# A change to a kernel

A Trainium2 kernel in raw Bass for eight cores. Each change is traced through the code before it is run; then its result is given, and at the end why.

## The inputs

From the reference program:

~~~python
D_MODEL = 2048
BATCH = 1
SEQ = 512
DEPTH = 1
CHUNK = 64
MIX_WIDTH = D_MODEL
HG_HEADS = 8
HG_HEAD_DIM = 128
HG_WIDTH = HG_HEADS * HG_HEAD_DIM
ATT_HEADS = 8
ATT_HEAD_DIM = 128
ATT_WIDTH = ATT_HEADS * ATT_HEAD_DIM
LEFT_CHUNKS = 8
BAND = (LEFT_CHUNKS + 1) * CHUNK
REL_CLIP = 128
D_FF = 5632
CONV_WIDTH = 3
PLE_DIM = 256
EPS = 1e-6
IN_SPLITS = (HG_WIDTH, HG_WIDTH, HG_WIDTH, HG_WIDTH, ATT_WIDTH, ATT_WIDTH, ATT_WIDTH)
IN_COLS = sum(IN_SPLITS)
kernel_name = "hybrid_hgrn2_chunkattn_convffn_ple"
_drawn_inputs = setup_inputs
def setup_inputs(seed: int = 0) -> dict:
    key = jax.random.key(seed)
    ks = jax.random.split(key, 20)
    f32 = jnp.float32
    nrm = lambda k, shape, s: jax.random.normal(k, shape, f32) * s
    return {
        "x": nrm(ks[0], (BATCH, SEQ, D_MODEL), 1.0),
        "p": nrm(ks[1], (DEPTH, BATCH, SEQ, PLE_DIM), 1.0),
        "norm_mix": 1.0 + nrm(ks[2], (DEPTH, D_MODEL), 0.02),
        "w_in": nrm(ks[3], (DEPTH, D_MODEL, IN_COLS), D_MODEL ** -0.5),
        "lb_logits": nrm(ks[4], (DEPTH + 1, HG_WIDTH), 0.5),
        "hg_norm": 1.0 + nrm(ks[5], (DEPTH, HG_HEAD_DIM), 0.02),
        "rel_bias": nrm(ks[6], (DEPTH, ATT_HEADS, 2 * REL_CLIP + 1), 0.5),
        "w_out": nrm(ks[7], (DEPTH, MIX_WIDTH, D_MODEL), MIX_WIDTH ** -0.5),
        "norm_ffn": 1.0 + nrm(ks[8], (DEPTH, D_MODEL), 0.02),
        "w_up": nrm(ks[9], (DEPTH, D_MODEL, 2 * D_FF), D_MODEL ** -0.5),
        "conv_w": nrm(ks[10], (DEPTH, CONV_WIDTH, 2 * D_FF), CONV_WIDTH ** -0.5),
        "conv_b": nrm(ks[11], (DEPTH, 2 * D_FF), 0.02),
        "w_down": nrm(ks[12], (DEPTH, D_FF, D_MODEL), D_FF ** -0.5),
        "norm_ple": 1.0 + nrm(ks[13], (DEPTH, D_MODEL), 0.02),
        "w_ple_gate": nrm(ks[14], (DEPTH, D_MODEL, D_MODEL), D_MODEL ** -0.5),
        "w_ple_proj": nrm(ks[15], (DEPTH, PLE_DIM, D_MODEL), PLE_DIM ** -0.5),
        "final_norm": 1.0 + nrm(ks[16], (D_MODEL,), 0.02),
    }
def setup_inputs(seed=0):
    import zlib
    import numpy as np
    out = dict(_drawn_inputs(seed))
    spreads = {}
    factors = {'norm_mix': 4.549,
     'hg_norm': 5.919,
     'norm_ffn': 12.469,
     'conv_b': 12.382,
     'norm_ple': 200.0,
     'final_norm': 24.528,
     'p': 8.0,
     'w_ple_gate': 8.0,
     'w_ple_proj': 8.0}
    for name, (base, spread) in spreads.items():
        noise = np.random.default_rng([zlib.crc32(name.encode()), seed]).standard_normal(out[name].shape)
        drawn = base * np.exp(spread * noise) if base else spread * noise
        out[name] = __import__('jax').numpy.asarray(drawn.astype(out[name].dtype))
    for name, factor in factors.items():
        out[name] = (out[name] * factor).astype(out[name].dtype)
    return out
~~~

## The kernel

This version passes the check below. Parts that the changes do not touch are left out, as marked.

~~~python
from contextlib import ExitStack
import concourse.bass as bass
from concourse import mybir
F32 = mybir.dt.float32
F32R = mybir.dt.float32r
U32 = mybir.dt.uint32
ALU = mybir.AluOpType
ACT = mybir.ActivationFunctionType
AX = mybir.AxisListType
CORES = 8
P = 128
S = 512
D = 2048
KT = D // P
HEADS = 8
OWN = S // CORES
HALO = 2
T = OWN + HALO
ST = S // P
HIST = S - P
Q0 = P - T
FFT = 5632 // P
# ... lines 23 to 25 left out
LEVELS = 8
GH = 4
# ... lines 28 to 42 stand in the diff
OF = []
_own = [(_kind, _c, _k) for _kind, _c in OWN_PARTS for _k in range(8)]
for (_kind, _h), _follow in zip([(_kind, _h) for _kind in "KF" for _h in range(HEADS)],
                                [(0, 0), (0, 4), (4, 0)] + [(2, 2), (3, 2), (2, 3)] * 2 + [(2, 2), (3, 2), (3, 0)] + [(0, 0)] * 4):
    for _k in range(2):
        OF.append((_kind, _h, _k))
        OF += [_own.pop(0) for _ in range(_follow[_k])]
assert not _own
for _kind, _count, _halves in [
        ("V", 4, 8),
        ("O", DC, KT // 2),
        ("U", 2 * UC, KT // 2),
        ("D", DC, FFT // 2),
        ("G", DC, KT // 2)]:
    for _c in range(_count):
        OF += [(_kind, _c, _k) for _k in range(_halves)]
        if (_kind, _c) == ("D", 0):
            OF += [("E", _e, _k) for _e in range(DC) for _k in range(PK // 2)]
FIRST, LAST = {}, {}
for _n, (_kind, _c, _) in enumerate(OF):
# ... lines 63 to 69 stand in the diff
    while left > 0:
        n += 1
# ... lines 72 to 75 left out
AQ_T = [at for kind, at, _ in OWN_TURNS if kind == "AQ"]
SC_AT, PT_AT = [], []
for _h in range(HEADS):
    SC_AT.append(max([LAST["K", _h] + 2, AQ_T[_h // GH] + 1] + [x + 2 for x in SC_AT[-1:]]))
    PT_AT.append(max([step_after(SC_AT[-1], 3.5)] + [x + 1 for x in PT_AT[-1:]]))
# ... lines 81 to 85 left out
H_SQUARED = [LAST["O", DC - 1] + 4, LAST["D", DC - 1] + 1]
H_TURN = {}
for _r, _kind in enumerate("OD"):
# ... lines 89 to 95 stand in the diff
    return ap.rearrange("p (b two m) -> p b two m", two=2, m=m)[:, :, 1, :]
def build(nc, xT, x_own, gains, w_all, lb_logits, hg_gain, bias_rows, halo_flag, conv, pT, masks, eye,
          gain_rows, outT):
    with ExitStack() as ctx:
        def sem(name):
            return ctx.enter_context(nc.semaphore(name))
        cursor = [(nc.sbuf_base + 63) // 64 * 64]
        def put(name, shape, dt=F32):
            size = 4
            for d in shape[1:]:
                size *= d
# ... lines 107 to 115 stand in the diff
        conv_c = put("conv_c", [P, 2 * FFT, 4])
        ones = put("ones", [P, P])
# ... lines 118 to 134 left out
        window_end, cursor[0] = cursor[0], window_at
        gain_row = put("gain_row", [P, D // 2])
        assert cursor[0] <= window_end
        cursor[0] = window_end
# ... lines 139 to 145 left out
        cursor[0] = score_at
        own_tok = [put(f"own_tok{i}", [P, S]) for i in range(2)]
        cursor[0] = score_at
# ... lines 149 to 154 left out
        cursor[0] = head_at
# ... lines 156 to 160 left out
        cursor[0] = score_at
        tap = [[put(f"tap{half}_{i}", [P, 4, OWN]) for i in range(3)] for half in range(2)]
# ... lines 163 to 167 left out
        assert cursor[0] <= head_end
        post_end = max(cursor[0], score_at + 2 * 4 * UW)
# ... lines 170 to 176 stand in the diff
        bias = put("bias", [P, HEADS, S])
        bias_end = cursor[0]
        cursor[0] = bias_at
# ... lines 180 to 183 left out
        cursor[0] = parts_at = bias_end - 2 * 4 * KT * T
# ... lines 185 to 187 left out
        cursor[0] = parts_at
        n_both = put("n_both", [P, KT, 2 * OWN], F32R)
# ... lines 190 to 196 stand in the diff
        xs_end = cursor[0]
        cursor[0] = xs_at
# ... lines 199 to 202 left out
        gate = put("gate", [P, HEADS, T])
        assert cursor[0] <= xs_end
# ... lines 205 to 211 stand in the diff
        f_both = put("f_both", [P, FFT, 2 * OWN], F32R)
        f_tmp = put("f_tmp", [P, 4, OWN])
        p_hi = put("p_hi", [P, PK, OWN], F32R)
        p_lo = put("p_lo", [P, PK, OWN], F32R)
        assert cursor[0] <= xs_end
        cursor[0] = out_row_at
        out_row = [put(f"out_row{c}", [P, S]) for c in range(DC - 1)]
        late_row = put("late_row", [P, D // 2])
        assert cursor[0] <= xs_end
        cursor[0] = xs_end
        a_at = cursor[0]
        a_hi = put("a_hi", [P, KT, S], F32R)
        a_lo = put("a_lo", [P, KT, S], F32R)
# ... lines 225 to 232 stand in the diff
        unit_in = [sem(f"unit_in{i}") for i in range(RING + MORE + EARLY)]
        first_in = [sem(f"first_in{i}") for i in range(4)]
# ... lines 235 to 238 left out
        h_in = sem("h_in")
        row_in = sem("row_in")
# ... lines 241 to 245 left out
        ms_done = sem("ms_done")
        root_ready = sem("root_ready")
# ... lines 248 to 254 stand in the diff
        own_turned = sem("own_turned")
        own_ready = sem("own_ready")
# ... lines 257 to 283 left out
        y_att = sem("y_att")
        yh_ready = sem("yh_ready")
        yl_ready = sem("yl_ready")
        h_ready = sem("h_ready")
# ... lines 288 to 294 left out
        n_high = sem("n_high")
        n_ready = sem("n_ready")
# ... lines 297 to 302 stand in the diff
        f_ready = sem("f_ready")
        fh_ready = sem("fh_ready")
# ... lines 305 to 310 left out
        row_moved = sem("row_moved")
        row_applied = sem("row_applied")
# ... lines 313 to 315 left out
        slot_of, load_of, before = [], [], []
        last_in = {}
        for u in range(HALVES // 2):
            later = u - MIXER // 2
            if later < 0:
                i = u % RING
            elif later < EARLY:
                i = RING + MORE + later
            else:
                i = NEXT[(later - EARLY) % (RING + MORE)]
            before.append(last_in.get(i))
            load_of.append(1 if i not in last_in else load_of[last_in[i]] + 1)
            slot_of.append(i)
            last_in[i] = u
        def landed(n):
            if n < 4:
                return first_in[n], 16
            if n >= HALVES - 2:
                return last_in_half[n - HALVES + 2], 16
            return unit_in[slot_of[n // 2]], 16 * (load_of[n // 2] - (slot_of[n // 2] < 2))
# ... lines 336 to 341 stand in the diff
        @block.sync
        def _(sp):
            def load_x(i):
                sp.dma_start(xs[:, 2 * i:2 * i + 2, :], xT[:, 2 * i:2 * i + 2, :]).then_inc(x_in[i], 16)
            def load_half(n):
                sp.dma_start(raw(n), w_all[n // 2][:, n % 2 * HW:n % 2 * HW + HW]).then_inc(landed(n)[0], 16)
# ... lines 348 to 353 left out
                load_x(i)
            load_half(2)
# ... lines 356 to 364 stand in the diff
                    sp.wait_ge(half_done, FIRST["V", 3] + 2 * ((slot_of[u] - RING) // 2) + 2)
                if u == HALVES // 2 - 1:
                    load_half(2 * u)
                    load_half(2 * u + 1)
                else:
                    sp.dma_start(ring[slot_of[u]][:], w_all[u]).then_inc(unit_in[slot_of[u]], 16)
            for i in range(DC):
                cols = slice(S * i, S * i + S)
                sp.wait_ge(*((res_act, i + 1) if i < 2 else (res_dve, i - 1)))
                sp.dma_start(outT[:, cols], h[0:OWN, cols]).then_inc(stored, 16)
            sp.wait_ge(stored, 16 * DC)
        @block.gpsimd
        def _(pool):
# ... lines 378 to 380 left out
            for i, m in enumerate(POOL_SQ):
                pool.wait_ge(x_in[m // 2], 16)
                pool.wait_ge(sq_added[0], i + 1)
                nc.gpsimd.tensor_tensor(sq[0][:], xs[:, m, :], xs[:, m, :], ALU.mult).then_inc(sq_ready[0], 1)
                pool.wait_ge(sq_ready[0], i + 1)
                nc.gpsimd.tensor_tensor(sq_sum[0][:], sq_sum[0][:], sq[0][:], ALU.add).then_inc(sq_added[0], 1)
# ... lines 387 to 397 stand in the diff
                    pool.wait_ge(conv_ready, j + 1)
                    pool.wait_ge(silu_done, c + 1)
                    if c:
                        pool.wait_ge(fl_ready, c)
                    nc.gpsimd.tensor_tensor(f_tmp[:], silu[:], t2, ALU.mult).then_inc(f_ready, 1)
# ... lines 403 to 435 stand in the diff
                    act.wait_ge(sq_added[1], i)
                nc.scalar.activation(sq[1 + i % 2][:], xs[:, m, :], ACT.Square).then_inc(sq_ready[1], 1)
            def copy_own(i, kind, c):
                act.wait_ge(half_done, LAST[kind, c] + 1)
# ... lines 440 to 443 left out
                nc.scalar.activation(own_tok[i % 2][0:T, :], bank[2 + i % 2][0:T, :], ACT.Copy,
                                     scale=tok_rstd[0:T, ST:ST + 1]).then_inc(own_copied, 1)
            def take_own(i, kind, c):
                act.wait_ge(own_turned, i + 1)
                src = bank[6 + i % 2][:, 0:GH * T].rearrange("p (h t) -> p h t", t=T)
                if kind == "AQ":
                    inst = nc.scalar.activation(aq[:, GH * c:GH * c + GH, :], src, ACT.Copy)
                elif kind == "RQ":
                    act.wait_ge(q_zeroed, 1)
                    inst = nc.scalar.activation(qg[c][:].rearrange("p (h t) -> p h t", t=P)[:, :, Q0:P], src, ACT.Silu)
                else:
                    inst = nc.scalar.activation(gate[:, GH * c:GH * c + GH, :], src, ACT.Silu)
                inst.then_inc(own_ready, 1)
# ... lines 457 to 461 left out
            def copy_prob(hd):
                act.wait_ge(pt_done, hd + 1)
                nc.scalar.activation(prob_t[:, hd, :, :].rearrange("p j t -> p (j t)"), bank[5][:, 0:ST * T],
                                     ACT.Copy).then_inc(pt_copied, 1)
            def sigmoids(hd):
# ... lines 467 to 470 left out
                nc.scalar.activation(k_sig[:], f_pre[:], ACT.Sigmoid, scale=-1.0).then_inc(f_sigs, 1)
            def copy_values(c):
                if c:
                    act.wait_ge(mix_done, c)
                for j in (0, 2):
                    act.wait_ge(iv_done, (ST - 1) * c + j + 1)
                    nc.scalar.activation(iv[:, j, :], bank[j][:], ACT.Copy,
                                         scale=tok_rstd[:, j:j + 1]).then_inc(iv_act, 1)
            def copy_hist(g):
                act.wait_ge(hist_done, g + 1)
                for i in range(2):
                    nc.scalar.activation(
                        inter[:, GH * g + 2 * i:GH * g + 2 * i + 2, :, :].rearrange("p h j t -> p (h j t)"),
                        bank[4 + i][:, 0:2 * (ST - 1) * T], ACT.Copy).then_inc(hist_copied, 1)
# ... lines 485 to 487 left out
            def root_o(g):
                act.wait_ge(hg_ms, g + 1)
                nc.scalar.activation(o_rs[:, 0:GH * T], bank[7][:, 0:GH * T], ACT.Sqrt, bias=eps[:],
                                     scale=1.0 / P).then_inc(hg_root, 1)
            def copy_att(c):
# ... lines 493 to 496 left out
                nc.scalar.activation(dst[:, :, OWN:T], src[:, :, 0:HALO], ACT.Copy).then_inc(y_att, 1)
            def y_high(i):
                act.wait_ge(*((y_ready, i + 1) if i < 2 else (y_att, i - 1)))
                nc.scalar.activation(y_hi[:, GH * i:GH * i + GH, :], y[:, GH * i:GH * i + GH, :],
                                     ACT.Copy).then_inc(yh_ready, 1)
            def square_h(r, c, tokens):
                act.wait_ge(h_ready, DC * r + c + 1)
                nc.scalar.activation(h_sq[0:tokens, :], h[0:tokens, S * c:S * c + S], ACT.Square,
                                     accum_out=ssq[0:tokens, r, c:c + 1]).then_inc(h_squared, 1)
            def root_h(r, tokens):
                act.wait_ge(h_summed, r + 1)
                nc.scalar.activation(h_root[0:tokens, r:r + 1], ss[0:tokens, r:r + 1], ACT.Sqrt, bias=eps[0:tokens, :],
                                     scale=1.0 / D).then_inc(root_ready, 1)
            def stream_high(r, c):
                act.wait_ge(nf_ready, DC * r + c + 1)
                tiles = slice(4 * c, 4 * c + 4)
                dst = n_both[:, tiles, 0:OWN] if r else n_hi[:, tiles, :]
                nc.scalar.activation(dst, n_f[:, tiles, 0:OWN if r else T], ACT.Copy).then_inc(n_high, 1)
            def copy_u(j):
                act.wait_ge(half_done, LAST["U", j] + 1)
                if j >= 2:
                    act.wait_ge(u_turned, j - 1)
                if j == 0:
# ... lines 520 to 525 stand in the diff
                    act.wait_ge(f_ready, c)
                nc.scalar.activation(silu[:], tap[0][2][:], ACT.Silu).then_inc(silu_done, 1)
            def f_high(c):
                act.wait_ge(f_ready, c + 1)
                nc.scalar.activation(f_both[:, 4 * c:4 * c + 4, 0:OWN], f_tmp[:], ACT.Copy).then_inc(fh_ready, 1)
            def upper_gate(c):
                act.wait_ge(half_done, LAST["G", c] + 1)
                if c >= 2:
                    act.wait_ge(h_ready, 2 * DC + c - 1)
                nc.scalar.activation(g_sig[c % 2][0:OWN, :], bank[4 + c][OWN:2 * OWN, :], ACT.Copy).then_inc(gu_ready, 1)
            def sigmoid_gate(c):
# ... lines 537 to 542 left out
                else:
                    act.wait_ge(half_done, HALVES)
                    act.wait_ge(h_ready, 2 * DC + c - 1)
                    src = bank[4 + c][0:OWN, :]
                nc.scalar.activation(sig, src, ACT.Sigmoid, scale=h_rstd[0:OWN, 1:2]).then_inc(gs_ready, 1)
# ... lines 548 to 551 left out
            for m in range(KT):
                if m % 2 == 0:
                    act.wait_ge(x_in[m // 2], 16)
                nc.scalar.activation(a_hi[:, m, :], xs[:, m, :], ACT.Copy,
                                     scale=gain[:, 0, m:m + 1]).then_inc(nh_ready, 1)
# ... lines 557 to 572 left out
            act.dma_start(bias[0:T], bias_rows).then_inc(const_in, 16)
            act.dma_start(conv_c[:], conv).then_inc(const_in, 16)
# ... lines 575 to 578 left out
            nc.scalar.activation(root[:], bank[7][:], ACT.Sqrt, bias=eps[:], scale=1.0 / D)
            nc.scalar.activation(tok_root[:, 0:ST], bank[6][:, 0:2 * ST].rearrange("p (j two) -> p j two", two=2)[:, :, 0],
                                 ACT.Sqrt, bias=eps[:], scale=1.0 / D)
            nc.scalar.activation(tok_root[0:T, ST:ST + 1], bank[6][0:T, 2 * ST:2 * ST + 1],
                                 ACT.Sqrt, bias=eps[0:T, :], scale=1.0 / D).then_inc(root_ready, 1)
            for n in range(1, HALVES + 5):
# ... lines 585 to 590 left out
                for c in range(DC - 1):
                    if n == LAST["G", c] + 1:
# ... lines 593 to 599 stand in the diff
                    nc.scalar.activation(lb[:, 1:3, :], lb[:, 1:3, :], ACT.Exp).then_inc(lb_exp, 1)
                for i, (kind, at, c) in enumerate(OWN_TURNS):
                    if n == at + 1:
# ... lines 603 to 610 left out
                for g in range(2):
# ... lines 612 to 616 left out
                        root_o(g)
                    if n == REC_AT[g] + 3:
                        y_high(g)
                    if n == ATT_AT[g] + 1:
                        copy_att(g)
                        y_high(2 + g)
                if n == MIXER:
                    act.wait_ge(lo_ready, MIXER + 2)
                    act.dma_start(h[0:T, :], x_own).then_inc(h_in, 16)
                if n == FIRST["V", 2]:
                    act.wait_ge(tile_read, 2 * HEADS)
                    act.wait_ge(lvl_masked, 2 * LEVELS)
                    act.dma_start(gain_row[:], gain_rows).then_inc(row_in, 16)
                for c in range(DC):
                    if n == LAST["O", c] + 1:
                        square_h(0, c, T)
                    if n == LAST["D", c] + 1:
                        square_h(1, c, OWN)
                for r in range(2):
                    if n == H_SQUARED[r] + 2:
                        root_h(r, (T, OWN)[r])
# ... lines 638 to 646 stand in the diff
                for c in range(DC):
                    if n == LAST["G", c] + (3 if c < DC - 1 else 1):
                        sigmoid_gate(c)
                    if n == LAST["G", c] + (7 if c < DC - 1 else 4):
# ... lines 651 to 654 left out
            for c in range(2):
                cols = slice(S * c, S * c + S)
                act.wait_ge(h_factored, 3)
                act.wait_ge(row_applied, c + 1)
                nc.scalar.activation(h[0:OWN, cols], out_row[c][0:OWN, :], ACT.Copy,
                                     scale=h_rstd[0:OWN, 2:3]).then_inc(res_act, 1)
        @block.vector
        def _(dve):
            steps = [0]
            def step(inst):
                steps[0] += 1
                inst.then_inc(dve_steps, 1)
            def settle():
# ... lines 668 to 675 stand in the diff
                nc.vector.scalar_tensor_tensor(a_lo[:, m, :], xs[:, m, :], gain[:, 0, m:m + 1],
                                               a_hi[:, m, :].bitcast(F32), ALU.mult, ALU.subtract).then_inc(nl_ready, 1)
            def lower_bounds():
                dve.wait_ge(const_in, 8 * 16)
                nc.vector.tensor_copy(halo_first[0:T, 0:HALO], ident[0:T, OWN:T])
                nc.vector.tensor_copy(halo_first[0:T, HALO:T], ident[0:T, 0:OWN]).then_inc(order_ready, 1)
                step(nc.vector.tensor_tensor(lb[:, 0, :], lbl[:, 0, :], lbl[:, 1, :], ALU.max))
                settle()
                nc.vector.tensor_tensor(lb[:, 1, :], lbl[:, 0, :], lb[:, 0, :], ALU.subtract)
                nc.vector.tensor_tensor(lb[:, 2, :], lbl[:, 1, :], lb[:, 0, :], ALU.subtract).then_inc(lb_step, 1)
                dve.wait_ge(lb_exp, 1)
                step(nc.vector.tensor_tensor(lb[:, 3, :], lb[:, 1, :], lb[:, 2, :], ALU.add))
# ... lines 688 to 694 left out
            def evac_tile(t, dst):
                dve.wait_ge(half_done, (LAST["K", t] if t < HEADS else LAST["F", t - HEADS]) + 1)
                if t > HEADS:
                    dve.wait_ge(f_prep, t - HEADS)
                nc.vector.tensor_tensor(dst[:], bank[t % 2][:], rstd[:], ALU.mult).then_inc(tile_read, 1)
# ... lines 700 to 703 left out
            def softmax(hd):
# ... lines 705 to 708 left out
                nc.vector.scalar_tensor_tensor(prob[b][0:T, :], bank[4][0:T, :], float(P) ** -0.5, bias[0:T, hd, :],
                                               ALU.mult, ALU.add).then_inc(sc_read, 1)
# ... lines 711 to 716 left out
                nc.vector.tensor_scalar(prob[b][0:T, :], prob[b][0:T, :], row_inv[0:T, b:b + 1], None,
                                        ALU.mult).then_inc(sc_prob, 1)
# ... lines 719 to 723 left out
            def decays(hd):
                g, at = hd // GH, hd % GH * P
# ... lines 726 to 735 left out
                nc.vector.scalar_tensor_tensor(k_hist[g][:, hd % GH, 1:HIST], k_sig[:, 1:HIST], rest,
                                               f_pre[:, 0:HIST - 1], ALU.mult, ALU.mult).then_inc(f_prep, 1)
            def halves(buf, m):
                return buf[:, 0:S].rearrange("p (b two m) -> p b two m", two=2, m=m)
            def level(g, lvl):
                q, k, f = qg[g], kg[g], fg[g]
                dve.wait_ge(lvl_done, LEVELS * g + lvl + 1)
                if lvl == 0:
                    dve.wait_ge(f_prep, GH * g + GH)
                    dve.wait_ge(own_ready, RQ_AT + g + 1)
                    nc.vector.tensor_tensor(q[:], q[:], f[:, 0:S], ALU.mult).then_inc(lvl_ready, 1)
# ... lines 747 to 768 left out
            def copy_values(c):
                if c:
                    dve.wait_ge(mix_done, c)
                for j in (1, 3):
                    dve.wait_ge(*((iv_done, (ST - 1) * c + j + 1) if j < ST - 1 else (half_done, LAST["V", c] + 1)))
                    nc.vector.tensor_scalar(iv[:, j, :], bank[j][:], tok_rstd[:, j:j + 1], None,
                                            ALU.mult).then_inc(iv_dve, 1)
            def gate_o(g):
                dve.wait_ge(mix_done, g + 1)
                nc.vector.scalar_tensor_tensor(
                    o_gate[:, 0:GH * T], bank[6][:, 0:GH * T], hgn[:, 0:1],
                    gate[:, GH * g:GH * g + GH, :].rearrange("p h t -> p (h t)"), ALU.mult, ALU.mult).then_inc(hg_og, 1)
            def norm_o(g):
# ... lines 782 to 788 left out
                nc.vector.tensor_tensor(dst[:, :, OWN:T], src[:, :, 0:HALO], rs[:, :, 0:HALO], ALU.mult).then_inc(y_ready, 1)
            def y_low(i):
                dve.wait_ge(yh_ready, i + 1)
                cols = slice(GH * i, GH * i + GH)
                nc.vector.tensor_tensor(y_lo[:, cols, :], y[:, cols, :], y_hi[:, cols, :].bitcast(F32),
                                        ALU.subtract).then_inc(yl_ready, 1)
            def add_out(c):
                if c == 0:
                    dve.wait_ge(h_in, 16)
                dve.wait_ge(half_done, LAST["O", c] + 1)
                cols = h[0:T, S * c:S * c + S]
                nc.vector.tensor_tensor(cols, cols, bank[c][0:T, :], ALU.add).then_inc(h_ready, 1)
            def add_down(c):
                dve.wait_ge(half_done, LAST["D", c] + 1)
                cols = h[0:OWN, S * c:S * c + S]
                step(nc.vector.tensor_tensor(cols, cols, bank[4 + c][0:OWN, :], ALU.add))
                settle()
                nc.vector.tensor_tensor(cols, cols, bank[4 + c][OWN:2 * OWN, :], ALU.add).then_inc(h_ready, 1)
            def sum_h(r):
# ... lines 808 to 813 left out
                nc.vector.tensor_reduce(ss[0:tokens, r:r + 1], src, AX.X, ALU.add).then_inc(h_summed, 1)
            def factor_h(r):
                tokens = OWN if r else T
                dve.wait_ge(root_ready, r + 2)
                inst = nc.vector.reciprocal(h_rstd[0:tokens, r:r + 1], h_root[0:tokens, r:r + 1])
                if r == 0:
                    step(inst)
                    settle()
                    inst = nc.vector.tensor_tensor(h_rstd[0:T, 0:1], h_rstd[0:T, 0:1], flag[0:T, :], ALU.mult)
                inst.then_inc(h_factored, 1)
            def stream_gain(r, c):
# ... lines 825 to 829 left out
                if r == 0:
                    nc.vector.tensor_tensor(dst[:, :, 0:HALO], src[:, :, OWN:T], g.to_broadcast([P, 4, HALO]), ALU.mult)
                    nc.vector.tensor_tensor(dst[:, :, HALO:T], src[:, :, 0:OWN], g.to_broadcast([P, 4, OWN]),
                                            ALU.mult).then_inc(nf_ready, 1)
                else:
                    nc.vector.tensor_tensor(dst[:, :, 0:OWN], src, g.to_broadcast([P, 4, OWN]), ALU.mult).then_inc(nf_ready, 1)
            def stream_low(r, c):
                dve.wait_ge(n_high, DC * r + c + 1)
                tiles = slice(4 * c, 4 * c + 4)
                hi, lo = (n_both[:, tiles, 0:OWN], n_both[:, tiles, OWN:]) if r else (n_hi[:, tiles, :], n_lo[:, tiles, :])
                nc.vector.tensor_tensor(lo, n_f[:, tiles, 0:OWN if r else T], hi.bitcast(F32), ALU.subtract).then_inc(n_ready, 1)
            def taps(j):
                c, half = divmod(j, 2)
                dve.wait_ge(u_turned, j + 1)
# ... lines 844 to 850 stand in the diff
            def sum_gate(c):
                dve.wait_ge(gu_ready, c + 1)
                sig = g_sig[c % 2][0:OWN, :]
                nc.vector.tensor_tensor(sig, sig, bank[4 + c][0:OWN, :], ALU.add).then_inc(gate_summed, 1)
            def apply_gate(c):
                dve.wait_ge(gs_ready, c + 1)
                dve.wait_ge(half_done, LAST["E", c] + 1)
                sig = g_sig[c % 2][0:OWN, :]
                step(nc.vector.tensor_tensor(sig, sig, bank[c][0:OWN, :], ALU.mult))
                settle()
                cols = h[0:OWN, S * c:S * c + S]
                nc.vector.tensor_tensor(cols, cols, sig, ALU.add).then_inc(h_ready, 1)
            nc.vector.memset(sq_sum[1][:], 0.0).then_inc(sq_added[1], 1)
            def add_square(i):
                dve.wait_ge(sq_ready[1], i + 1)
                dve.wait_ge(sq_added[1], i + 1)
                nc.vector.tensor_tensor(sq_sum[1][:], sq_sum[1][:], sq[1 + i % 2][:], ALU.add).then_inc(sq_added[1], 1)
# ... lines 868 to 880 left out
            nc.vector.tensor_tensor(sq_sum[1][:], sq_sum[1][:], sq_sum[0][:], ALU.add).then_inc(sq_added[1], 1)
# ... lines 882 to 890 left out
            for n in range(1, HALVES + 5):
# ... lines 892 to 894 left out
                for c in range(DC):
                    if n == LAST["O", c] + 1:
                        add_out(c)
                    if n == LAST["D", c] + 1:
# ... lines 899 to 905 left out
                    stream_gain(*H_TURN[n - 1])
                if n - 3 in H_TURN:
# ... lines 908 to 914 stand in the diff
                for g in range(2):
# ... lines 916 to 933 left out
                for r in range(2):
                    if n == H_SQUARED[r] + 1:
                        sum_h(r)
# ... lines 937 to 943 stand in the diff
                    nc.vector.tensor_tensor(p_lo[:], p_own[:], p_hi[:].bitcast(F32), ALU.subtract).then_inc(pl_ready, 1)
                for c in range(DC):
                    if n == LAST["G", c] + 1 and c < DC - 1:
                        sum_gate(c)
                    if n == LAST["G", c] + (5 if c < DC - 1 else 3):
# ... lines 949 to 952 left out
            cols = slice(2 * S, 3 * S)
            dve.wait_ge(row_moved, 1)
            dve.wait_ge(row_applied, 3)
            nc.vector.tensor_scalar(h[0:OWN, cols], out_row[2][0:OWN, :], h_rstd[0:OWN, 2:3], None,
                                    ALU.mult).then_inc(res_dve, 1)
            cols = slice(3 * S, 4 * S)
            nc.vector.scalar_tensor_tensor(h[0:OWN, cols], h[0:OWN, cols], h_rstd[0:OWN, 2:3], row_gain(DC - 1),
                                           ALU.mult, ALU.mult).then_inc(res_dve, 1)
        @block.tensor
# ... lines 962 to 968 stand in the diff
                if k == 0 and t >= 2:
# ... lines 970 to 998 left out
            def own_columns(n, k, out, x_hi, x_lo, t0, t1, tiles, ready=None):
                for kk in range(2):
# ... lines 1001 to 1005 left out
                    nc.tensor.matmul(out, x_lo[:, kt, t0:t1], hi, start=False, stop=False)
                    mm = nc.tensor.matmul(out, x_hi[:, kt, t0:t1], lo, start=False, stop=kt == tiles - 1)
# ... lines 1008 to 1019 left out
                return mm
# ... lines 1021 to 1028 stand in the diff
                    mm = window_values(n, i, k)
                elif kind in ("AQ", "RQ", "OG"):
# ... lines 1031 to 1038 left out
                elif kind == "U":
                    if k == 0:
                        pe.wait_ge(*((u_copied, i - 1) if i >= 2 else (h_ready, i + 1)))
                    mm = own_columns(n, k, bank[i % 2][0:T, :], n_hi, n_lo, 0, T, KT, (n_ready, 0) if i == 0 else None)
                elif kind == "D":
                    mm = paired_columns(n, k, bank[4 + i], f_both, FFT, (fl_ready, 0) if i == 0 else None)
                elif kind == "E":
# ... lines 1046 to 1051 stand in the diff
                        mm = paired_columns(n, k, bank[4 + i], n_both, KT, (n_ready, DC) if i == 0 else None)
                    else:
                        mm = own_columns(n, k, bank[4 + i][0:OWN, :], n_both[:, :, 0:OWN], n_both[:, :, OWN:], 0, OWN, KT)
                mm.then_inc(half_done, 1)
            def window_norm():
                pe.wait_ge(sq_added[1], len(ACT_SQ) + 2)
                nc.tensor.matmul(bank[7][:], ones[:], sq_sum[1][:], start=True, stop=True)
                for j in range(ST + 1):
                    cols = slice(j * P, (j + 1) * P) if j < ST else slice(S - T, S)
                    mm = nc.tensor.matmul(bank[6][0:cols.stop - cols.start, 2 * j:2 * j + 2], sq_sum[1][:, cols],
# ... lines 1062 to 1085 left out
            def level(g, lvl):
# ... lines 1087 to 1096 left out
                for c in range(GH):
                    cols = slice(c * P, (c + 1) * P)
# ... lines 1099 to 1105 left out
            def history(g):
# ... lines 1107 to 1112 left out
                for i in range(GH):
                    for j in range(ST - 1):
                        at = (i % 2 * (ST - 1) + j) * T
# ... lines 1116 to 1147 left out
            def turn_h(r, c):
                tokens = (T, OWN)[r]
                pe.wait_ge(h_ready, DC * r + c + 1)
                if r == 0 and c == 0:
                    pe.wait_ge(y_att, 2)
# ... lines 1153 to 1157 left out
            def sort_tokens():
                pe.wait_ge(h_squared, DC)
                pe.wait_ge(order_ready, 1)
                nc.tensor.matmul(bank[4][0:T, S - DC:S], halo_first[0:T, :], ssq[0:T, 0, :], start=True,
                                 stop=True).then_inc(h_sorted, 1)
# ... lines 1163 to 1168 stand in the diff
                mm.then_inc(u_turned, 1)
            for n in range(HALVES):
# ... lines 1171 to 1177 left out
                for i, (_, at, _) in enumerate(OWN_TURNS):
                    if n == at:
# ... lines 1180 to 1199 left out
def kernel(x, p, norm_mix, w_in, lb_logits, hg_norm, rel_bias, w_out, norm_ffn,
# ... lines 1201 to 1209 left out
    WIDTH = HEADS * P
    def tiles(part, hd):
        at = part * WIDTH + hd * P
# ... lines 1213 to 1254 left out
    for core in range(CORES):
# ... lines 1256 to 1278 left out
~~~

## The check

Each version is built for the chip and then run in the instruction-level simulator with its race detector on. The run must end, and the outputs must be finite and agree with the reference within bounds. A version can fail by a data race, a semaphore race, a deadlock, NaN or inf, wrong values, a read of memory that it has not written, or a refusal by the build. The simulator fills memory that was never written with NaN and refuses most reads of bytes that still belong to an earlier tile.

## Change 1, to the kernel above

~~~diff
--- before.py
+++ after.py
@@ -28,15 +28,15 @@
 POOL_SQ = list(range(0, KT, 2))
 ACT_SQ = list(range(1, KT, 2))
 SQ_AFTER = [5, 12]
-RING = 4
+RING = 5
 QUARTERS = 8
 MORE = QUARTERS + 1
-NEXT = [12, 0, 1, 4, 5, 2, 6, 7, 3, 8, 9, 10, 11]
+NEXT = [13, 1, 2, 5, 6, 3, 7, 8, 4, 9, 10, 0, 11, 12]
 EARLY = 3
 UW = 2048
 HW = UW // 2
-NSPLIT = 4
-AHEAD = NSPLIT - 1
+NHIGH = 6
+AHEAD = NHIGH - 1
 DC = D // S
 UC = FFT // 4
 OWN_PARTS = [("AQ", 0), ("AQ", 1), ("OG", 0), ("OG", 1), ("RQ", 0), ("RQ", 1)]
@@ -63,7 +63,6 @@
     FIRST.setdefault((_kind, _c), _n)
     LAST[_kind, _c] = _n
 HALVES = len(OF)
-SHARED = FIRST["E", 0]
 MIXER = FIRST["O", 0]
 def step_after(n, us):
     left = us
@@ -89,7 +88,6 @@
     for _c in range(DC):
         H_TURN[LAST[_kind, _c] + (3 if _c < DC - 1 else 2)] = (_r, _c)
 assert LEVEL_AT[0] + LEVELS <= LEVEL_AT[1] and LEVEL_AT[1] + LEVELS <= REC_AT[0]
-LOW_DVE = 3 * HW // 4
 def level_offset(m):
     return 1024 - 1024 // m
 def odd_blocks(ap, m):
@@ -107,9 +105,19 @@
             off = cursor[0]
             cursor[0] += (size + 31) // 32 * 32
             return nc.alloc_sbuf_tensor_at(name, shape, dt, offset=off)
-        ring = [put(f"ring{i}", [P, UW]) for i in range(RING)]
-        w_hi = [put(f"w_hi{i}", [P, HW], F32R) for i in range(NSPLIT)]
-        w_lo = [put(f"w_lo{i}", [P, HW], F32R) for i in range(NSPLIT)]
+        ring, low_ring = [], []
+        def put_unit(name):
+            at = cursor[0]
+            raw_unit = put(name, [P, UW])
+            cursor[0] = at
+            return raw_unit, put(f"{name}_lo", [P, UW], F32R)
+        def add_unit(name):
+            raw_unit, low_unit = put_unit(name)
+            ring.append(raw_unit)
+            low_ring.append(low_unit)
+        for i in range(RING):
+            add_unit(f"ring{i}")
+        w_hi = [put(f"w_hi{i}", [P, HW], F32R) for i in range(NHIGH)]
         tok_root = put("tok_root", [P, ST + 1])
         tok_rstd = put("tok_rstd", [P, ST + 1])
         gain = put("gain", [P, 4, KT])
@@ -170,7 +178,7 @@
         cursor[0] = score_at
         n_f = put("n_f", [P, KT, T])
         cursor[0] = score_at
-        early = [put(f"early{i}", [P, UW]) for i in range(2)]
+        early = [put_unit(f"early{i}") for i in range(2)]
         assert cursor[0] <= head_end
         cursor[0] = head_end
         bias_at = cursor[0]
@@ -190,7 +198,7 @@
         assert cursor[0] <= bias_end
         cursor[0] = parts_at - 4 * UW
         assert cursor[0] >= post_end
-        middle = put("middle", [P, UW])
+        middle = put_unit("middle")
         cursor[0] = bias_end
         xs_at = cursor[0]
         xs = put("xs", [P, KT, S])
@@ -205,7 +213,7 @@
         cursor[0] = late_at
         aq = put("aq", [P, HEADS, T])
         cursor[0] = xs_at
-        early.insert(0, put("early2", [P, UW]))
+        early.insert(0, put_unit("early2"))
         cursor[0] = xs_at
         h = put("h", [P, D])
         out_row_at = cursor[0]
@@ -225,8 +233,10 @@
         a_end = cursor[0]
         for i in range(QUARTERS):
             cursor[0] = a_at + i % 2 * (a_end - a_at) // 2 + i // 2 * 4 * UW
-            ring.append(put(f"ring{RING + i}", [P, UW]))
-        ring += [middle] + early
+            add_unit(f"ring{RING + i}")
+        for raw_unit, low_unit in [middle] + early:
+            ring.append(raw_unit)
+            low_ring.append(low_unit)
         cursor[0] = a_end
         assert cursor[0] <= nc.sbuf_usable_end, (cursor[0], nc.sbuf_usable_end)
         bank = [ctx.enter_context(nc.psum_tensor(f"bank{i}", [P, S], F32)) for i in range(8)]
@@ -248,7 +258,6 @@
         rstd_ready = sem("rstd_ready")
         hi_ready = sem("hi_ready")
         lo_ready = sem("lo_ready")
-        lo_pool = sem("lo_pool")
         half_done = sem("half_done")
         tile_read = sem("tile_read")
         own_copied = sem("own_copied")
@@ -297,6 +306,7 @@
         u_copied = sem("u_copied")
         u_turned = sem("u_turned")
         taps_ready = sem("taps_ready")
+        last_tap = sem("last_tap")
         pool_steps = sem("pool_steps")
         conv_ready = sem("conv_ready")
         silu_done = sem("silu_done")
@@ -336,6 +346,9 @@
         def raw(n):
             at = n % 2 * HW
             return ring[slot_of[n // 2]][:, at:at + HW]
+        def low_part(n):
+            at = n % 2 * HW
+            return low_ring[slot_of[n // 2]][:, at:at + HW]
         def row_gain(c):
             return (gain_row, late_row)[c // 2][0:OWN, c % 2 * S:c % 2 * S + S]
         block = ctx.enter_context(nc.Block())
@@ -356,9 +369,7 @@
             load_half(3)
             for u in range(2, HALVES // 2):
                 if before[u] is not None:
-                    sp.wait_ge(lo_ready, 2 * before[u] + 2)
-                    if 2 * before[u] >= SHARED:
-                        sp.wait_ge(lo_pool, 2 * before[u] + 2 - SHARED)
+                    sp.wait_ge(half_done, 2 * before[u] + 2)
                 elif slot_of[u] >= RING + QUARTERS:
                     sp.wait_ge(y_ready, 2)
                 elif u >= RING:
@@ -387,11 +398,9 @@
             for j in range(2 * UC):
                 c, half = divmod(j, 2)
                 t0, t1, t2 = (tap[half][i][:] for i in range(3))
-                at = 4 * j
                 pool.wait_ge(taps_ready, j + 1)
-                nc.gpsimd.tensor_tensor(t1, t1, t0, ALU.add)
-                nc.gpsimd.tensor_tensor(t2, t2, conv_c[:, at:at + 4, 3:4].to_broadcast([P, 4, OWN]),
-                                        ALU.add).then_inc(pool_steps, 1)
+                nc.gpsimd.tensor_tensor(t1, t1, t0, ALU.add).then_inc(pool_steps, 1)
+                pool.wait_ge(last_tap, j + 1)
                 pool.wait_ge(pool_steps, j + 1)
                 nc.gpsimd.tensor_tensor(t2, t2, t1, ALU.add).then_inc(conv_ready, 1)
                 if half:
@@ -403,33 +412,23 @@
                     pool.wait_ge(fh_ready, c + 1)
                     nc.gpsimd.tensor_tensor(f_both[:, 4 * c:4 * c + 4, OWN:], f_tmp[:],
                                             f_both[:, 4 * c:4 * c + 4, 0:OWN].bitcast(F32), ALU.subtract).then_inc(fl_ready, 1)
-            for n in range(SHARED, HALVES + 4):
-                if n == FIRST["G", 1]:
-                    pool.wait_ge(row_in, 16)
-                    pool.wait_ge(half_done, LAST["D", DC - 1] + 1)
-                    pool.wait_ge(lo_pool, n - SHARED)
-                    nc.gpsimd.tensor_copy(late_row[0:OWN, :], gain_row[OWN:2 * OWN, :]).then_inc(row_moved, 1)
+            pool.wait_ge(row_in, 16)
+            pool.wait_ge(half_done, LAST["D", DC - 1] + 1)
+            nc.gpsimd.tensor_copy(late_row[0:OWN, :], gain_row[OWN:2 * OWN, :]).then_inc(row_moved, 1)
+            for c in range(DC - 1):
+                cols = slice(S * c, S * c + S)
+                if c == DC - 2:
                     pool.wait_ge(row_moved, 1)
-                for c in range(DC - 1):
-                    if n == LAST["G", c] + 12:
-                        cols = slice(S * c, S * c + S)
-                        pool.wait_ge(row_in, 16)
-                        if c == DC - 2:
-                            pool.wait_ge(row_moved, 1)
-                        pool.wait_ge(h_ready, 2 * DC + c + 1)
-                        nc.gpsimd.tensor_tensor(out_row[c][0:OWN, :], h[0:OWN, cols], row_gain(c),
-                                                ALU.mult).then_inc(row_applied, 1)
-                if n < HALVES:
-                    pool.wait_ge(hi_ready, n + 1)
-                    nc.gpsimd.tensor_tensor(w_lo[n % NSPLIT][:, LOW_DVE:], raw(n)[:, LOW_DVE:],
-                                            w_hi[n % NSPLIT][:, LOW_DVE:].bitcast(F32), ALU.subtract).then_inc(lo_pool, 1)
+                pool.wait_ge(h_ready, 2 * DC + c + 1)
+                nc.gpsimd.tensor_tensor(out_row[c][0:OWN, :], h[0:OWN, cols], row_gain(c),
+                                        ALU.mult).then_inc(row_applied, 1)
         @block.scalar
         def _(act):
             def high(n):
                 act.wait_ge(*landed(n))
-                if n >= NSPLIT:
-                    act.wait_ge(half_done, n - NSPLIT + 1)
-                nc.scalar.activation(w_hi[n % NSPLIT][:], raw(n), ACT.Copy).then_inc(hi_ready, 1)
+                if n >= NHIGH:
+                    act.wait_ge(half_done, n - NHIGH + 1)
+                nc.scalar.activation(w_hi[n % NHIGH][:], raw(n), ACT.Copy).then_inc(hi_ready, 1)
             def square(m):
                 i = ACT_SQ.index(m)
                 if i >= 2:
@@ -520,6 +519,16 @@
                     act.wait_ge(h_factored, 1)
                 nc.scalar.activation(u_tok[j % 2][0:T, :], bank[j % 2][0:T, :], ACT.Copy,
                                      scale=h_rstd[0:T, 0:1]).then_inc(u_copied, 1)
+            def tap_last(j):
+                c, half = divmod(j, 2)
+                act.wait_ge(u_turned, j + 1)
+                if c:
+                    act.wait_ge(*((silu_done, c) if half == 0 else (f_ready, c)))
+                for k in range(4):
+                    at = 4 * j + k
+                    inst = nc.scalar.activation(tap[half][2][:, k, :], bank[2 + half][:, k * T + HALO:(k + 1) * T],
+                                                ACT.Identity, bias=conv_c[:, at, 3:4], scale=conv_c[:, at, 2:3])
+                inst.then_inc(last_tap, 1)
             def silu_gate(c):
                 act.wait_ge(conv_ready, 2 * c + 1)
                 if c:
@@ -593,7 +602,7 @@
                         upper_gate(c)
                 if n - 2 in H_TURN:
                     stream_high(*H_TURN[n - 2])
-                if 3 < n < HALVES - AHEAD:
+                if 6 < n + AHEAD < HALVES and n > 1:
                     high(n + AHEAD)
                 if n == LB_AT:
                     act.wait_ge(lb_step, 1)
@@ -638,9 +647,11 @@
                 for j in range(2 * UC):
                     if n == LAST["U", j] + 1:
                         copy_u(j)
-                    if j % 2 == 0 and n == LAST["U", j] + 6:
+                    if n == LAST["U", j] + 5:
+                        tap_last(j)
+                    if j % 2 == 0 and n == LAST["U", j] + 10:
                         silu_gate(j // 2)
-                    if j % 2 == 1 and n == LAST["U", j] + 7:
+                    if j % 2 == 1 and n == LAST["U", j] + 11:
                         f_high(j // 2)
                 if n == LAST["O", 1]:
                     nc.scalar.activation(p_hi[:], p_own[:], ACT.Copy).then_inc(ph_ready, 1)
@@ -668,8 +679,7 @@
                 dve.wait_ge(dve_steps, steps[0])
             def low(n):
                 dve.wait_ge(hi_ready, n + 1)
-                cols = slice(0, LOW_DVE if n >= SHARED else HW)
-                nc.vector.tensor_tensor(w_lo[n % NSPLIT][:, cols], raw(n)[:, cols], w_hi[n % NSPLIT][:, cols].bitcast(F32),
+                nc.vector.tensor_tensor(low_part(n), raw(n), w_hi[n % NHIGH][:].bitcast(F32),
                                         ALU.subtract).then_inc(lo_ready, 1)
             def window_low(m):
                 dve.wait_ge(nh_ready, m + 1)
@@ -844,7 +854,7 @@
                 if c:
                     dve.wait_ge(*((silu_done, c) if half == 0 else (f_ready, c)))
                 u = bank[2 + half][:, 0:4 * T].rearrange("p (m t) -> p m t", t=T)
-                for i in range(3):
+                for i in range(2):
                     inst = nc.vector.tensor_tensor(tap[half][i][:], u[:, :, i:i + OWN],
                                                    conv_c[:, 4 * j:4 * j + 4, i:i + 1].to_broadcast([P, 4, OWN]), ALU.mult)
                 inst.then_inc(taps_ready, 1)
@@ -908,7 +918,7 @@
                     stream_low(*H_TURN[n - 3])
                 if n == LAST["D", DC - 1] + 1:
                     low(n + AHEAD - 1)
-                if 3 < n < HALVES - AHEAD and n != LAST["D", DC - 1]:
+                if 6 < n + AHEAD < HALVES and n > 1 and n != LAST["D", DC - 1]:
                     low(n + AHEAD)
                 if n == LB_AT:
                     lower_bounds()
@@ -937,7 +947,7 @@
                     if n == H_SQUARED[r] + 3:
                         factor_h(r)
                 for j in range(2 * UC):
-                    if n == LAST["U", j] + 4:
+                    if n == LAST["U", j] + 5:
                         taps(j)
                 if n == LAST["O", 1]:
                     dve.wait_ge(ph_ready, 1)
@@ -962,7 +972,7 @@
         def _(pe):
             def parts(n, kk, width):
                 cols = slice(kk * width, (kk + 1) * width)
-                return w_hi[n % NSPLIT][:, cols], w_lo[n % NSPLIT][:, cols]
+                return w_hi[n % NHIGH][:, cols], low_part(n)[:, cols]
             def window_tile(n, kind, i, k):
                 t = i + (HEADS if kind == "F" else 0)
                 out = bank[t % 2][:]
@@ -1021,8 +1031,6 @@
             def half_unit(n):
                 kind, i, k = OF[n]
                 pe.wait_ge(lo_ready, n + 1)
-                if n >= SHARED:
-                    pe.wait_ge(lo_pool, n - SHARED + 1)
                 if kind in "KF":
                     mm = window_tile(n, kind, i, k)
                 elif kind == "V":
@@ -1046,6 +1054,8 @@
                     if i == 0:
                         pe.wait_ge(pl_ready, 1)
                     pe.wait_ge(*((u_copied, 2 * UC - 1 + i) if i < 2 else (taps_ready, 2 * UC - 3 + i)))
+                    if i >= 2:
+                        pe.wait_ge(last_tap, 2 * UC - 3 + i)
                     mm = own_columns(n, k, bank[i][0:OWN, :], p_hi, p_lo, 0, OWN, PK)
                 else:
                     if i < DC - 1:
@@ -1163,6 +1173,8 @@
             def turn_u(j):
                 pe.wait_ge(u_copied, j + 1)
                 pe.wait_ge(*((taps_ready, j - 1) if j >= 2 else (h_ready, 2 + j + 1)))
+                if j >= 2:
+                    pe.wait_ge(last_tap, j - 1)
                 for k in range(4):
                     mm = nc.tensor.transpose(bank[2 + j % 2][:, k * T:(k + 1) * T], u_tok[j % 2][0:T, k * P:(k + 1) * P],
                                              ident[0:T, 0:T])
~~~

### Trace

1. The diff, hunk by hunk.
- Constants: `RING` 4→5, `NEXT` 13→14 entries, `NSPLIT=4` becomes `NHIGH=6`, `AHEAD` 3→5. `SHARED` and `LOW_DVE` go.
- Allocation: `w_lo` goes. `put_unit` lays a raw tile and an F32R `_lo` tile at one offset. This covers `ring`, `early`, `middle`, `early2` and the quarters.
- Semaphores: `lo_pool` goes, `last_tap` comes. `low_part(n)` is new.
- SP: reload of a slot waits on `half_done` instead of `lo_ready`/`lo_pool`.
- Pool: the third tap and its bias leave; the low-part loop leaves; row work stays.
- ACT: `high` uses six buffers; `tap_last` reads `bank[2 + half]` and writes `tap[half][2]`; `silu_gate` and `f_high` move 4 later.
- DVE: `low` writes `low_part(n)` over `raw(n)`; `taps` makes two taps and moves to `LAST["U", j] + 5`.
- PE: `parts` returns `low_part`; new `last_tap` waits in "E" and `turn_u`; the `lo_pool` wait goes.

2. Space. Before: 4 × 8192 + 4 × 4096 + 4 × 4096 = 65536 bytes. After: 5 × 8192 + 6 × 4096 = 65536 bytes. The growth is zero, and each `_lo` tile adds nothing because the cursor is set back. This closes.

3. Counts. K and F give 32 halves, the own parts 48, V 32, so `MIXER` = 112. O ends at 143, U at 319. D0 takes 320–341, E 342–345, D1–D3 end at 411, G at 443. `HALVES` = 444, units 0–221.

4. Slots. The ring list holds 0–4, quarters 5–12, `middle` 13, then the early ones 14–16: 17 in all, matching `RING + MORE + EARLY` = 17. `NEXT` holds each of 0–13 once. Units 51, 52, 53, 54, 55 are the last mixer users of slots 1, 2, 3, 4, 0, and units 60, 61, 64, 67, 70 take those slots in that order. Quarter release is `FIRST["V", 3] + 2 * ((slot_of[u] - RING) // 2) + 2`, relative to `RING`, so it follows. This closes.

5. Reload with in-place low parts. Does a load overwrite a low part still to be multiplied? SP now waits `half_done` for `2 * before[u] + 2`, so unit 5 into slot 0 waits for 2, after halves 0 and 1. For `high(n + 5)` at iteration n, ACT waits `half_done` n, while PE half n needs only `lo_ready` n+1, produced five iterations earlier. No cycle appears here. At n = 2, `6 < n + AHEAD` admits `high(7)`; halves 0–6 are issued in left-out lines and cannot be checked.

6. In-place subtraction. `high` reads `raw(n)` and increments `hi_ready`; `low` waits `hi_ready` n+1 before overwriting. PE waits `lo_ready` n+1. Input and output have the same access pattern at the same address, so each element is read before its own write. At n = 411 `low(416)` is skipped and done at 412 before `low(417)`, so the order holds.

7. The lifetime of each slot has changed: its bytes were dead after `low`; now they live until the PE half finishes. Which other tiles alias slots, and what do their writers wait for?
- `early2` is put at `xs_at`, then `cursor[0] = xs_at` and `h = put("h", [P, D])`. `h` is 2048 × 4 = 8192 bytes per partition, and so is `early2`: an exact overlap.
- `early.insert(0, ...)` makes `early2` the first of `early`, so it is slot 14. Unit 56 has `later` = 0, hence i = `RING + MORE` = 14. Unit 56 is halves 112 and 113.
- The writer of `h` is on ACT: `if n == MIXER: act.wait_ge(lo_ready, MIXER + 2)` followed by `act.dma_start(h[0:T, :], x_own)`. That wait, 114, says that the low parts of halves 112 and 113 are written. It is unchanged.

8. Is there another order between that DMA and the PE? PE reads `low_part(112)` and `low_part(113)` through `parts` in "O" chunk 0, as matmul operands. ACT at iteration 112 has run `high(117)`, whose wait is `half_done` ≥ 117 − 6 + 1 = 112: halves 0–111 done, and nothing about 112 or 113. `lo_ready` 114 comes from DVE running five halves ahead, at iteration 109. The printed lines preceding the DMA in that iteration show no `half_done` 114. So the DMA may write partitions 0–65 of `early2` while PE multiplies from it. The previous version was covered because its low part lay in `w_lo` and `raw` was dead once `low` had run. This is an unordered write against a read. In time it is also near: half 112 has only just become next when the DMA is issued.

9. The other early slots. `early0` and `early1` (units 57, 58, halves 114–117) are laid from `score_at` on, as `n_f` and `tap` are. `n_f` is written by `stream_gain`, driven by `H_TURN` entries at 143 or earlier O chunks plus 3, the earliest being `LAST["O", 0]` + 3 = 122, or later by a turn on PE. PE order puts halves 114–117 before the turn, and matmuls complete in program order by the Trainium skill's tensor engine page. Lines of `stream_gain` are left out, so this is left without a finding.

10. `tap_last`. Slice `k * T + HALO : (k + 1) * T` has 64 columns, the same tokens as i = 2 in the old loop. Scale `conv_c[:, at, 2:3]` and bias `conv_c[:, at, 3:4]` are per-partition operands, legal on ACT. Values match the old product plus bias.

11. Can two engines meet on the PSUM bank? `taps(j)` on DVE and `tap_last(j)` on ACT both wait `u_turned` j+1, both run at `LAST["U", j] + 5`, and both read `bank[2 + half]` on all 128 partitions. Neither waits on the other: `last_tap` is waited on by Pool and PE, `taps_ready` by Pool and PE. The Trainium skill's PSUM page says that a ScalarE read and a VectorE read of one bank and quadrant at once collide, reads against reads included. For j = 0 nothing separates them. This is a second conflict of the same kind, first possible at about half 156.

12. Remaining hand-offs. Pool waits `taps_ready` then `last_tap` before `t2 + t1`; `pool_steps` orders the t1 sum. `turn_u` waits both semaphores at j−1 before reusing a bank. "E" waits both for banks 2 and 3. `f_high` for c = 10 runs at 330, and D0 needs tiles 40 on at half 340, so no deadlock shows. Pool's row work waits `half_done` 412 before touching rows, and `row_moved` still precedes the read of `late_row`.

13. Weighing. The earliest fault is at iteration 112: the `x_own` DMA into `h` is gated by `lo_ready`, which no longer covers the last reader of slot 14. It holds on every schedule as a missing order, so the race detector should report it before any value is compared. The unordered ACT and DVE reads of banks 2 and 3 come later and fall under the same letter. Wrong values would be only a consequence. The forecast is a data race.

Verdict before the run: it fails with a data race (chance of passing: 4 in 100).

### Result

The version failed with a data race.

~~~text
RaceCondition: Single-core race (core 0)
WRITE(h_145) without proper synchronization with prior op READ(early2_lo_144) which is PE instruction #2035, but this WRITE is only synchronized with PE instructions through #2032. The current op is SDMA packets on HWDGE queue of Activation (qActDynamicHW) engines 0,1,2,3,4,5,6,7,8,9,10 (#10 on engine 0).
Prior Instruction I-6515 :  PE Matmult out=[dt.float32@bank0_set:[[512, 66], [1, 512]]] in=[dt.float32r@early2_lo_144_set:[[2048, 128], [1, 512]], dt.float32r@y_hi_131_set:[[1056, 128], [1, 66]]] start_tensor_calc=False stop_tensor_calc=False tile_size=(128, 128) tile_position=(0, 0) 
Current Instruction I-1410 : ACT DMACopy wait:S[lo_ready]>=114 out=[dt.float32@h_145_set:[[2048, 66], [1, 2048]]] in=[dt.float32@in_x_own_set:[[2048, 66], [1, 2048]]] queue=qActDynamicHW mode=Copy oob_is_err=True cce_op=AluOpType.bypass single_packet=False ant_dge_precooked=True  update:S[h_in]+=16
~~~

## Trying a fix

Steps 7 and 8 found it: the DMACopy waiting `lo_ready`>=114 writes `h_145` while PE #2035 may read `early2_lo_144`; order reaches #2032 only. `half_done` 114 must cover both readers. Waiting two iterations later adds no stall. Step 11's unordered PSUM reads also need ordering.

~~~diff
--- before.py
+++ after.py
@@ -523,4 +523,5 @@
                 c, half = divmod(j, 2)
                 act.wait_ge(u_turned, j + 1)
+                act.wait_ge(taps_ready, j + 1)
                 if c:
                     act.wait_ge(*((silu_done, c) if half == 0 else (f_ready, c)))
@@ -630,6 +631,6 @@
                         copy_att(g)
                         y_high(2 + g)
-                if n == MIXER:
-                    act.wait_ge(lo_ready, MIXER + 2)
+                if n == MIXER + 2:
+                    act.wait_ge(half_done, MIXER + 2)
                     act.dma_start(h[0:T, :], x_own).then_inc(h_in, 16)
                 if n == FIRST["V", 2]:
~~~

At iteration 114 `high(119)` already waits for `half_done` 114, so the moved DMA adds no new dependency, and `h_in` is first needed at iteration 120. `taps_ready` orders the ACT reads after the DVE reads; `taps(j)` needs only ACT work placed before `tap_last(j)`, so no cycle appears. No space or count changes. The remaining risk is a later fault in the in-place slots or in left-out lines that the first race hid. Chance of passing: 80 in 100.

The patched version passed the check.

The run confirms that `half_done` 114 cures the reported race; the patched version was not run on a chip. It gives up the earlier issue of the `x_own` load, and the overlap of the `taps` and `tap_last` reads of one bank. The `taps_ready` wait follows the PSUM rule of step 11, but no run tested that hunk alone, so its need in this check is not proven.

## Why change 1 failed

The deciding rule comes from the code and the message: a wait that frees bytes must cover their last reader. Before the change the PE read the low part from `w_lo`, so the raw unit was dead once `low` had run, and a count of `lo_ready` was enough.

A run on the chip could go wrong too, since the Trainium skill's architecture page has the engines synchronize only through semaphores; overwritten weights would give wrong sums (not run).

The trace in hindsight. Steps 7 and 8 decided it, and the run of the patched version bears them out.

Step 8 is off by one where it puts `lo_ready` 114 at iteration 109: that count comes from `low(113)`, which DVE runs at iteration 108. The conclusion does not change. Step 9 is right that the earliest entry is 119 + 3 = 122, but its "143 or earlier O chunks plus 3" is false for the last: chunk 3 has + 2, giving 145.

Step 1 is false where it says that the third tap leaves Pool: its product was made on DVE, in `for i in range(3)`, and Pool loses only the addition of the bias.

Steps 5 and 9 rested partly on left-out lines. Step 11's collision of ACT and DVE reads is not settled by the runs: the first stopped before it, and the patched version already orders those reads. Step 11 goes too far where it calls it the same kind of conflict as the write against a read: two reads change no bytes, and what the PSUM page describes for them is a bank collision on the chip.

To carry over. When a result moves into the buffer of its own source, that buffer stays live until the result's last reader: recheck every wait that frees its bytes, including those of other tiles placed at the same offset.
